# A change to a kernel

A Trainium2 kernel in Tile. Each change is traced through the code before it is run; then its result is given, and at the end why.

## The inputs

From the reference program:

~~~python
D_MODEL = 1024
BATCH = 1
SEQ = 256
DEPTH = 1
HEAD_DIM = 64
MOBA_HEADS = D_MODEL // 128
MOBA_WIDTH = MOBA_HEADS * HEAD_DIM
DIFF_HEADS = D_MODEL // 256
DIFF_QK_WIDTH = DIFF_HEADS * 2 * HEAD_DIM
DIFF_VDIM = 2 * HEAD_DIM
DIFF_WIDTH = DIFF_HEADS * DIFF_VDIM
MIX_WIDTH = MOBA_WIDTH + DIFF_WIDTH
IN_WIDTH = 4 * MOBA_WIDTH + 2 * DIFF_QK_WIDTH + 2 * DIFF_WIDTH
MOBA_BLOCK = 256
MOBA_TOPK = 3
MOBA_QCHUNK = 32
DIFF_QBLOCK = 128
NORM_EPS = 1e-6
NEG_INF = -1e30
kernel_name = "hymba_moba_diffattn_alibi_block"
_drawn_inputs = setup_inputs
def setup_inputs(seed: int = 0) -> dict:
    key = jax.random.key(seed)
    ks = jax.random.split(key, 13)
    f32 = jnp.float32
    nrm = lambda k, shape: jax.random.normal(k, shape, dtype=f32)
    return {
        "x": nrm(ks[0], (BATCH, SEQ, D_MODEL)),
        "norm_g": 1.0 + 0.02 * nrm(ks[1], (DEPTH, D_MODEL)),
        "w_in": nrm(ks[2], (DEPTH, D_MODEL, IN_WIDTH)) * D_MODEL ** -0.5,
        "moba_q_norm": 1.0 + 0.02 * nrm(ks[3], (DEPTH, HEAD_DIM)),
        "moba_k_norm": 1.0 + 0.02 * nrm(ks[4], (DEPTH, HEAD_DIM)),
        "diff_q_norm": 1.0 + 0.02 * nrm(ks[5], (DEPTH, HEAD_DIM)),
        "diff_k_norm": 1.0 + 0.02 * nrm(ks[6], (DEPTH, HEAD_DIM)),
        "lambda_q1": 0.1 * nrm(ks[7], (DEPTH, HEAD_DIM)),
        "lambda_k1": 0.1 * nrm(ks[8], (DEPTH, HEAD_DIM)),
        "lambda_q2": 0.1 * nrm(ks[9], (DEPTH, HEAD_DIM)),
        "lambda_k2": 0.1 * nrm(ks[10], (DEPTH, HEAD_DIM)),
        "diff_subln": 1.0 + 0.02 * nrm(ks[11], (DEPTH, DIFF_VDIM)),
        "w_out": nrm(ks[12], (DEPTH, MIX_WIDTH, D_MODEL)) * MIX_WIDTH ** -0.5,
    }
def setup_inputs(seed=0):
    import zlib
    import numpy as np
    out = dict(_drawn_inputs(seed))
    spreads = {}
    factors = {'norm_g': 4.009,
     'moba_q_norm': 8.0,
     'moba_k_norm': 8.0,
     'diff_q_norm': 8.0,
     'diff_k_norm': 8.0,
     'lambda_q1': 25.992,
     'lambda_k1': 40.624,
     'lambda_q2': 21.78,
     'lambda_k2': 32.977,
     'diff_subln': 24.467}
    for name, (base, spread) in spreads.items():
        noise = np.random.default_rng([zlib.crc32(name.encode()), seed]).standard_normal(out[name].shape)
        drawn = base * np.exp(spread * noise) if base else spread * noise
        out[name] = __import__('jax').numpy.asarray(drawn.astype(out[name].dtype))
    for name, factor in factors.items():
        out[name] = (out[name] * factor).astype(out[name].dtype)
    return out
~~~

## The kernel

This version passes the check below. Lines that stand in the diff are not repeated here, as marked.

~~~python
from contextlib import ExitStack
import concourse.bass as bass
import concourse.tile as tile
from concourse import mybir
from concourse.masks import make_identity
from concourse._compat import with_exitstack
F32 = mybir.dt.float32
F32R = mybir.dt.float32r
I32 = mybir.dt.int32
AF = mybir.ActivationFunctionType
ALU = mybir.AluOpType
AX = mybir.AxisListType
P = 128
S = 256
D = 1024
KT = D // P
EPS = 1e-6
NEG = -1e34
FLT_MAX = 3.4e38
# ... lines 20 to 25 stand in the diff
    tc: tile.TileContext,
    x: bass.AP,
    xw: bass.AP,
    w: bass.AP,
    small: bass.AP,
    lam: bass.AP,
    out: bass.AP,
):
    nc = tc.nc
    const = ctx.enter_context(tc.tile_pool(name="const", bufs=1))
    raw_pool = ctx.enter_context(tc.tile_pool(name="raw", bufs=3))
# ... lines 37 to 58 stand in the diff
    ident = const.tile([P, P], F32, name="ident")
    make_identity(nc, ident)
    dist = const.tile([P, S], F32, name="dist")
    nc.gpsimd.iota(dist, pattern=[[1, S]], base=-P, channel_multiplier=-1,
                   allow_small_or_imprecise_dtypes=True)
    nc.gpsimd.affine_select(out=dist, in_=dist, pattern=[[-1, S]], compare_op=ALU.is_ge,
                            fill=NEG, base=P, channel_multiplier=1)
    bias = []
    for h in range(8):
        b = const.tile([P, S], F32, name=f"bias{h}")
        nc.gpsimd.tensor_scalar(out=b, in0=dist, scalar1=2.0 ** -(h + 1), scalar2=None, op0=ALU.mult)
        bias.append(b)
    kbd = [const.tile([P, 4, 2, S], F32R, name=f"kbd{i}") for i in range(2)]
    for t in kbd:
        nc.gpsimd.memset(t[0:64, :, 1, :].bitcast(F32), 0.0)
        nc.gpsimd.memset(t[64:128, :, 0, :].bitcast(F32), 0.0)
    xhi = const.tile([P, KT, S], F32R, name="xhi")
    xlo = const.tile([P, KT, S], F32R, name="xlo")
    def split_x(kt):
        src = first[kt][:, 0:S]
# ... lines 79 to 89 stand in the diff
        nc.vector.tensor_tensor(out=a, in0=a, in1=y, op=ALU.mult)
        nc.vector.scalar_tensor_tensor(out=y, in0=a, scalar=N2, in1=y, op0=ALU.add, op1=ALU.mult)
        nc.vector.scalar_tensor_tensor(out=a, in0=m, scalar=-0.5, in1=y, op0=ALU.mult, op1=ALU.mult)
        nc.vector.tensor_tensor(out=a, in0=a, in1=y, op=ALU.mult)
        if c is not None:
            nc.vector.tensor_tensor(out=y, in0=y, in1=c, op=ALU.mult)
# ... lines 96 to 411 stand in the diff
    x = np.ascontiguousarray(f["x"][0])
    w_in, w_out = f["w_in"][0], f["w_out"][0]
# ... lines 414 to 424 stand in the diff
    arrays = {"x": x, "xw": xw, "w": np.concatenate(pieces, 0), "small": small, "lam": np.tile(lam, (P, 1))}
    return {k: np.ascontiguousarray(v) for k, v in arrays.items()}
def kernel(**inputs):
    import concourse.bacc as _bacc
    import concourse.tile as _tile
    from concourse.bass_utils import run_bass_kernel_spmd as _run
    arrays = _layout(inputs)
    nc = _bacc.Bacc("TRN2", target_bir_lowering=False, num_devices=1)
    args = [nc.dram_tensor(n, a.shape, mybir.dt.from_np(a.dtype), kind="ExternalInput").ap()
            for n, a in arrays.items()]
    args.append(nc.dram_tensor("out", (S, D), F32, kind="ExternalOutput").ap())
    with _tile.TileContext(nc) as tc:
        kernel_body(tc, *args)
    r = _run(nc, [arrays], core_ids=[0])
    return r.results[0]["out"].reshape(1, S, D)
~~~

## The check

Each version is built for the chip and then run in the instruction-level simulator with its race detector on. The run must end, and the outputs must be finite and agree with the reference within bounds. A version can fail by a data race, a semaphore race, a deadlock, NaN or inf, wrong values, a read of memory that it has not written, or a refusal by the build. The simulator fills memory that was never written with NaN and refuses most reads of bytes that still belong to an earlier tile. Tile gives a tile its slot at its first write; tiles of one tag take their slots in the order in which the code first writes them, while other ready work may be reordered; a deadlock over slots is found when the kernel is built.

## Change 1, to the kernel above

~~~diff
--- before.py
+++ after.py
@@ -20,6 +20,23 @@
 MAGIC = float(0x5F1FFFF9)
 N1, N2 = 0.703952253, 0.703952253 * 2.38924456
 LAMBDA_INIT = 0.2
+LOAD_AHEAD, SPLIT_AHEAD = 16, 8
+CHUNKS = ["mg", "dq", "dk", "mq", "mk", "dv", "mv", "dg"]
+GAIN = {"mq": 8, "mk": 9, "dq": 10, "dk": 11, "subln": 12}
+PASSES = ((0, 0), (0, 1), (1, 0))
+MAPS = ((0, 0, S), (1, S, S), (0, 2 * S, P), (1, 2 * S + P, P))
+PLAN = {
+    16: ["post dq"], 21: ["T dq"],
+    24: ["post dk"], 29: ["T dk"], 30: ["rb"],
+    32: ["post mq"], 33: ["S d0"], 36: ["S d1"], 38: ["T mq"],
+    39: ["S d2"],
+    40: ["post mk"], 42: ["S d3"],
+    46: ["T mk"],
+    48: ["post dv"], 49: ["AT d0"], 50: ["AV d0", "S m0"], 51: ["AT d1"], 52: ["AV d1", "norm d"],
+    53: ["S m1"], 55: ["AT m0"],
+    56: ["post mv", "S m2"], 57: ["T d"], 58: ["AV m0", "AT m1"], 59: ["S m3"], 60: ["AV m1"], 62: ["AT m2"], 63: ["AV m2"],
+    65: ["AT m3"], 66: ["AV m3", "mix m"], 70: ["T m"],
+}
 @with_exitstack
 def kernel_body(
     ctx: ExitStack,
@@ -37,22 +54,22 @@
     wsp = ctx.enter_context(tc.tile_pool(name="wsp", bufs=6))
     work = ctx.enter_context(tc.tile_pool(name="work", bufs=2))
     stat = ctx.enter_context(tc.tile_pool(name="stat", bufs=3))
-    ps_proj = ctx.enter_context(tc.tile_pool(name="ps_proj", bufs=4, space=bass.MemoryType.PSUM))
-    ps_att = ctx.enter_context(tc.tile_pool(name="ps_att", bufs=2, space=bass.MemoryType.PSUM))
+    psum = ctx.enter_context(tc.tile_pool(name="psum", bufs=8, space=bass.MemoryType.PSUM))
+    ctx.enter_context(tc.manual_schedule(engines={mybir.EngineType.PE}))
+    def bank(name):
+        return psum.tile([P, 512], F32, tag="ps", name=name)
+    def tile768(name):
+        return work.tile([P, 768], F32, tag="p768", bufs=8, name=name)
     sm = const.tile([P, 16], F32, name="sm")
     first = []
     for kt in range(KT):
-        t = work.tile([P, 768], F32, tag="p768", bufs=8, name="first")
+        t = tile768("first")
         nc.sync.dma_start(out=t, in_=xw[kt])
         first.append(t)
         if kt == 0:
             nc.sync.dma_start(out=sm, in_=small)
     xn = const.tile([P, 2, D], F32, name="xn")
-    for t in range(2):
-        nc.sync.dma_start(out=xn[:, t], in_=x[t * P:(t + 1) * P])
     lv = const.tile([P, 2, 2, 64], F32, name="lv")
-    PIECE = {"dq": (0, 1), "dk": (2, 3), "mq": (4, 5), "mk": (6, 7), "dv": (8, 9), "mv": (10, 11),
-             "dg": (12, 13), "o0m": (14,), "o0d": (15,), "o1m": (16,), "o1d": (17,)}
     warm = const.tile([P, 2], F32, name="warm")
     nc.vector.memset(warm, 0.0)
     nc.scalar.activation(out=warm, in_=warm, func=AF.Sigmoid)
@@ -79,11 +96,10 @@
         nc.scalar.activation(out=xhi[:, kt], in_=src, func=AF.Copy, scale=sm[:, kt:kt + 1])
         nc.vector.scalar_tensor_tensor(out=xlo[:, kt], in0=src, scalar=sm[:, kt:kt + 1],
                                        in1=xhi[:, kt].bitcast(F32), op0=ALU.mult, op1=ALU.subtract)
-    def rsqrt_scaled(m, n, c=None):
+    def rsqrt_scaled(m, n, c, f):
         y = stat.tile([P, n], F32, tag="ny", name="ny")
         a = stat.tile([P, n], F32, tag="na", name="na")
         q = stat.tile([P, n], F32, tag="nq", name="nq")
-        f = stat.tile([P, n], F32, tag="nf", name="nf")
         nc.vector.tensor_scalar(out=y.bitcast(I32), in0=m.bitcast(I32), scalar1=-0.5, scalar2=MAGIC,
                                 op0=ALU.mult, op1=ALU.add)
         nc.vector.scalar_tensor_tensor(out=a, in0=m, scalar=-N1, in1=y, op0=ALU.mult, op1=ALU.mult)
@@ -96,316 +112,331 @@
         nc.vector.tensor_scalar(out=q, in0=a, scalar1=1.5, scalar2=2.5, op0=ALU.mult, op1=ALU.add)
         nc.vector.tensor_tensor(out=q, in0=q, in1=a, op=ALU.mult)
         nc.vector.scalar_tensor_tensor(out=f, in0=q, scalar=1.875, in1=y, op0=ALU.add, op1=ALU.mult)
-        return f
     r = const.tile([P, 2], F32, name="r")
     r2 = const.tile([P, 2], F32, name="r2")
+    rk = const.tile([P, 2, 8], F32, name="rk")
     rq = const.tile([P, 2, 8], F32, name="rq")
-    rk = const.tile([P, 2, 8], F32, name="rk")
     rb = const.tile([P, S], F32, name="rb")
     def row_stats():
         ssx = const.tile([P, 4], F32, name="ssx")
         for t in range(2):
             for c in range(2):
-                junk = work.tile([P, 512], F32, tag="tmp", bufs=4, name="junk")
+                junk = tile768("junk")[:, 0:512]
                 nc.scalar.activation(out=junk, in_=xn[:, t, c * 512:(c + 1) * 512], func=AF.Square,
                                      accum_out=ssx[:, 2 * t + c:2 * t + c + 1])
         m = const.tile([P, 2], F32, name="mx")
         nc.vector.tensor_reduce(out=m, in_=ssx.rearrange("p (t c) -> p t c", c=2), axis=AX.X, op=ALU.add)
         nc.vector.tensor_scalar(out=m, in0=m, scalar1=1.0 / D, scalar2=EPS, op0=ALU.mult, op1=ALU.add)
-        nc.vector.tensor_copy(out=r, in_=rsqrt_scaled(m, 2))
+        rsqrt_scaled(m, 2, None, r)
         nc.vector.scalar_tensor_tensor(out=r2, in0=r, scalar=1.0 / 64, in1=r, op0=ALU.mult, op1=ALU.mult)
-        ps = ps_proj.tile([P, 512], F32, tag="proj", name="rb_ps")
-        for t in range(2):
-            nc.tensor.transpose(ps[:, t * P:(t + 1) * P], r[:, t:t + 1].to_broadcast([P, P]), ident)
-        nc.scalar.activation(out=rb, in_=ps[:, 0:S], func=AF.Copy)
         rbc = r.unsqueeze(2).to_broadcast([P, 2, 8])
         nc.vector.tensor_copy(out=rk, in_=rbc)
         nc.vector.tensor_scalar(out=rq, in0=rbc, scalar1=0.125, scalar2=None, op0=ALU.mult)
-    raws = {}
-    def load_w(name):
-        for i, pc in enumerate(PIECE[name]):
-            t = raw_pool.tile([P, 2048], F32, tag="raw", name=f"w_{name}{i}")
-            nc.sync.dma_start(out=t, in_=w[pc])
-            raws[name, i] = t
-    def split_w(src, half):
-        sl = src[:, half * 1024:(half + 1) * 1024]
+    def row_bcast():
+        ps = bank("rb_ps")
+        for t in range(2):
+            nc.tensor.transpose(ps[:, t * P:(t + 1) * P], r[:, t:t + 1].to_broadcast([P, P]), ident)
+        nc.scalar.activation(out=rb, in_=ps[:, 0:S], func=AF.Copy)
+    nlam = const.tile([P, 1], F32, name="nlam")
+    def lambdas():
+        nc.sync.dma_start(out=lv.rearrange("p a b d -> p (a b d)"), in_=lam)
+        lsum = const.tile([P, 2], F32, name="lsum")
+        lprod = const.tile([P, 2, 64], F32, name="lprod")
+        nc.vector.tensor_tensor(out=lprod, in0=lv[:, :, 0, :], in1=lv[:, :, 1, :], op=ALU.mult)
+        nc.vector.tensor_reduce(out=lsum, in_=lprod, axis=AX.X, op=ALU.add)
+        lexp = const.tile([P, 2], F32, name="lexp")
+        nc.scalar.activation(out=lexp, in_=lsum, func=AF.Exp)
+        nc.vector.scalar_tensor_tensor(out=nlam, in0=lexp[:, 1:2], scalar=LAMBDA_INIT, in1=lexp[:, 0:1],
+                                       op0=ALU.subtract, op1=ALU.subtract)
+    raws, pieces = {}, {}
+    def load_w(i):
+        t = raw_pool.tile([P, 2048], F32, tag="raw", name=f"w{i}")
+        nc.sync.dma_start(out=t, in_=w[i])
+        raws[i] = t
+    def split_w(i):
         hi = wsp.tile([P, 1024], F32R, tag="whi", name="whi")
         lo = wsp.tile([P, 1024], F32R, tag="wlo", name="wlo")
-        nc.scalar.activation(out=hi, in_=sl, func=AF.Copy)
-        nc.vector.tensor_tensor(out=lo, in0=sl, in1=hi.bitcast(F32), op=ALU.subtract)
-        return hi, lo
-    def proj_nat(name):
-        load_w(name)
-        acc = [ps_proj.tile([P, 512], F32, tag="proj", name=f"acc_{name}{t}") for t in range(2)]
-        for i in range(2):
-            for half in range(2):
-                hi, lo = split_w(raws[name, i], half)
-                for j in range(2):
-                    kt = i * 4 + half * 2 + j
-                    c = slice(j * 512, (j + 1) * 512)
-                    for t in range(2):
-                        ts = slice(t * P, (t + 1) * P)
-                        nc.tensor.matmul(acc[t], lhsT=xhi[:, kt, ts], rhs=hi[:, c], start=kt == 0, stop=False)
-                        nc.tensor.matmul(acc[t], lhsT=xhi[:, kt, ts], rhs=lo[:, c], start=False, stop=False)
-                        nc.tensor.matmul(acc[t], lhsT=xlo[:, kt, ts], rhs=hi[:, c], start=False,
-                                         stop=kt == KT - 1)
-        return acc
-    def proj_first():
-        big = [ps_att.tile([P, 1024], F32, tag="att", name=f"acc_first{t}") for t in range(2)]
-        acc = [big[m // 2][:, (m % 2) * 512:(m % 2) * 512 + S] for m in range(4)]
-        for i in range(KT // 2):
-            hi = wsp.tile([P, 1024], F32R, tag="whi", name="whi")
-            lo = wsp.tile([P, 1024], F32R, tag="wlo", name="wlo")
+        if i < 4:
             for j in range(2):
-                kt = 2 * i + j
-                split_x(kt)
-                src, o = first[kt][:, S:768], j * 512
-                nc.scalar.activation(out=hi[:, o:o + 512], in_=src, func=AF.Copy)
-                nc.vector.tensor_tensor(out=lo[:, o:o + 512], in0=src, in1=hi[:, o:o + 512].bitcast(F32),
-                                        op=ALU.subtract)
-                for m in range(4):
-                    c = slice(o + m * P, o + (m + 1) * P)
-                    nc.tensor.matmul(acc[m], lhsT=hi[:, c], rhs=xhi[:, kt], start=kt == 0, stop=False)
-                    nc.tensor.matmul(acc[m], lhsT=hi[:, c], rhs=xlo[:, kt], start=False, stop=False)
-                    nc.tensor.matmul(acc[m], lhsT=lo[:, c], rhs=xhi[:, kt], start=False, stop=kt == KT - 1)
-        return acc
-    def proj_T_m(name, m):
-        if m == 0:
-            load_w(name)
-        hi, lo = split_w(raws[name, m // 2], m % 2)
-        acc = ps_proj.tile([P, 512], F32, tag="proj", name=f"acc_{name}{m}")
-        for kt in range(KT):
+                src, o = first[2 * i + j][:, S:768], slice(j * 512, (j + 1) * 512)
+                split_x(2 * i + j)
+                nc.scalar.activation(out=hi[:, o], in_=src, func=AF.Copy)
+                nc.vector.tensor_tensor(out=lo[:, o], in0=src, in1=hi[:, o].bitcast(F32), op=ALU.subtract)
+        else:
+            h = (i % 2) * 1024
+            sl = raws[(i - 4) // 2][:, h:h + 1024]
+            nc.scalar.activation(out=hi, in_=sl, func=AF.Copy)
+            nc.vector.tensor_tensor(out=lo, in0=sl, in1=hi.bitcast(F32), op=ALU.subtract)
+        pieces[i] = (hi, lo)
+    acc = {}
+    def unit_nat(name, kt, piece):
+        if kt == 0:
+            acc[name] = [bank(f"acc_{name}{t}") for t in range(2)]
+        wp = pieces[piece]
+        c = slice((kt % 2) * 512, (kt % 2) * 512 + 512)
+        for t in range(2):
+            ts = slice(t * P, (t + 1) * P)
+            for i, (a, b) in enumerate(PASSES):
+                nc.tensor.matmul(acc[name][t], lhsT=(xhi, xlo)[a][:, kt, ts], rhs=wp[b][:, c],
+                                 start=kt == 0 and i == 0, stop=kt == KT - 1 and i == 2)
+    def unit_T(name, u, piece):
+        m, half = u // 2, u % 2
+        if half == 0:
+            acc[name, m] = bank(f"acc_{name}{m}")
+        wp = pieces[piece]
+        for kt in range(half * 4, half * 4 + 4):
             c = slice(kt * P, (kt + 1) * P)
-            nc.tensor.matmul(acc[:, 0:S], lhsT=hi[:, c], rhs=xhi[:, kt], start=kt == 0, stop=False)
-            nc.tensor.matmul(acc[:, 0:S], lhsT=hi[:, c], rhs=xlo[:, kt], start=False, stop=False)
-            nc.tensor.matmul(acc[:, 0:S], lhsT=lo[:, c], rhs=xhi[:, kt], start=False, stop=kt == KT - 1)
-        return acc[:, 0:S]
-    def qk_post(acc, gain, is_q):
+            for i, (a, b) in enumerate(PASSES):
+                nc.tensor.matmul(acc[name, m][:, 0:S], lhsT=wp[a][:, c], rhs=(xhi, xlo)[b][:, kt],
+                                 start=kt == 0 and i == 0, stop=kt == KT - 1 and i == 2)
+    def T_banks(nat):
+        res = []
+        for t in range(2):
+            ps = bank("T_ps")
+            for b in range(4):
+                nc.tensor.transpose(ps[:, b * P:(b + 1) * P], nat[t][:, b * P:(b + 1) * P], ident)
+            res.append(ps)
+        return res
+    nat, qk = {}, {}
+    def post_qk(name):
         ss = stat.tile([P, 2, 8], F32, tag="ss", name="ss")
+        m = stat.tile([P, 16], F32, tag="m", name="m")
         for t in range(2):
             sq = work.tile([P, 512], F32, tag="tmp", bufs=4, name="sq")
-            nc.scalar.activation(out=sq, in_=acc[t], func=AF.Square)
+            nc.scalar.activation(out=sq, in_=acc[name][t], func=AF.Square)
             nc.vector.tensor_reduce(out=ss[:, t], in_=sq.rearrange("p (h d) -> p h d", d=64), axis=AX.X,
                                     op=ALU.add)
-        m = stat.tile([P, 16], F32, tag="m", name="m")
-        for t in range(2):
             nc.vector.tensor_scalar(out=m[:, 8 * t:8 * t + 8], in0=ss[:, t], scalar1=r2[:, t:t + 1], scalar2=EPS,
                                     op0=ALU.mult, op1=ALU.add)
-        f = rsqrt_scaled(m, 16, (rq if is_q else rk).rearrange("p t h -> p (t h)"))
-        f = f.rearrange("p (t h) -> p t h", t=2)
-        ps = ps_att.tile([P, 1024], F32, tag="att", name="qkT_ps")
+        f = stat.tile([P, 16], F32, tag="f", name="f")
+        rsqrt_scaled(m, 16, (rq if name[1] == "q" else rk).rearrange("p t h -> p (t h)"), f)
+        nat[name] = []
         for t in range(2):
             qn = work.tile([P, 512], F32, tag="tmp", bufs=4, name="qn")
             nc.vector.tensor_tensor(out=qn.rearrange("p (h d) -> p h d", d=64),
-                                    in0=acc[t].rearrange("p (h d) -> p h d", d=64),
-                                    in1=f[:, t].unsqueeze(2).to_broadcast([P, 8, 64]), op=ALU.mult)
-            for pr in range(4):
-                nc.tensor.transpose(ps[:, pr * S + t * P:pr * S + (t + 1) * P], qn[:, pr * P:(pr + 1) * P], ident)
-        if is_q:
-            hi = work.tile([P, 4, S], F32R, tag="thi", name="qhi")
-            lo = work.tile([P, 4, S], F32R, tag="tlo", name="qlo")
-            nc.scalar.activation(out=hi.rearrange("p a b -> p (a b)"), in_=ps, func=AF.Copy, scale=gain)
-            nc.vector.scalar_tensor_tensor(out=lo.rearrange("p a b -> p (a b)"), in0=ps, scalar=gain,
-                                           in1=hi.rearrange("p a b -> p (a b)").bitcast(F32),
-                                           op0=ALU.mult, op1=ALU.subtract)
-            return hi, lo
-        for c in range(2):
-            rows = slice(c * 64, (c + 1) * 64)
-            src = ps[rows].rearrange("p (a b) -> p a b", a=4)
-            nc.scalar.activation(out=kbd[0][rows, :, c, :], in_=src, func=AF.Copy, scale=gain[rows])
-            nc.vector.scalar_tensor_tensor(out=kbd[1][rows, :, c, :], in0=src, scalar=gain[rows],
-                                           in1=kbd[0][rows, :, c, :].bitcast(F32),
-                                           op0=ALU.mult, op1=ALU.subtract)
-        return kbd
-    def v_post(acc):
-        hi = work.tile([P, 2, 512], F32R, tag="vhi", bufs=1, name="vhi")
-        lo = work.tile([P, 2, 512], F32R, tag="vlo", bufs=1, name="vlo")
-        for t in range(2):
-            nc.scalar.activation(out=hi[:, t], in_=acc[t], func=AF.Copy, scale=r[:, t:t + 1])
-            nc.vector.scalar_tensor_tensor(out=lo[:, t], in0=acc[t], scalar=r[:, t:t + 1],
-                                           in1=hi[:, t].bitcast(F32), op0=ALU.mult, op1=ALU.subtract)
-        return hi, lo
-    MAPS = [(0, 0, S), (1, S, S), (0, 2 * S, P), (1, 2 * S + P, P)]
-    def softmax_pair(pr, q, k, biases):
-        qhi, qlo = q
-        khi, klo = k
-        ps = ps_att.tile([P, 1024], F32, tag="att", name="s_ps")
-        for o, n, qs, ks in ((0, 512, slice(P, 2 * P), slice(0, S)), (512, 256, slice(0, P), slice(0, P))):
-            ops = ((qhi, khi), (qhi, klo), (qlo, khi))
-            for i, (a, b) in enumerate(ops):
-                nc.tensor.matmul(ps[:, o:o + n], lhsT=a[:, pr, qs], rhs=b[:, pr, :, ks],
+                                    in0=acc[name][t].rearrange("p (h d) -> p h d", d=64),
+                                    in1=f[:, 8 * t:8 * t + 8].unsqueeze(2).to_broadcast([P, 8, 64]), op=ALU.mult)
+            nat[name].append(qn)
+    def T_qk(name):
+        gain = sm[:, GAIN[name]:GAIN[name] + 1]
+        banks = T_banks(nat[name])
+        if name[1] == "q":
+            qk[name] = [work.tile([P, 4, S], F32R, tag=t, name=name) for t in ("thi", "tlo")]
+            rows = [(slice(0, P), [t for t in qk[name]])]
+        else:
+            qk[name] = kbd
+            rows = [(slice(c * 64, c * 64 + 64), [t[:, :, c] for t in kbd]) for c in range(2)]
+        for t in range(2):
+            ts = slice(t * P, (t + 1) * P)
+            for rs, (hi, lo) in rows:
+                src = banks[t][rs].rearrange("p (a b) -> p a b", a=4)
+                nc.scalar.activation(out=hi[rs, :, ts], in_=src, func=AF.Copy, scale=gain[rs])
+                nc.vector.scalar_tensor_tensor(out=lo[rs, :, ts], in0=src, scalar=gain[rs],
+                                               in1=hi[rs, :, ts].bitcast(F32), op0=ALU.mult, op1=ALU.subtract)
+    vv = {}
+    def post_v(name):
+        vv[name] = work.tile([P, 2, 512], F32, tag="v", name=name)
+        for t in range(2):
+            nc.scalar.activation(out=vv[name][:, t], in_=acc[name][t], func=AF.Copy, scale=r[:, t:t + 1])
+    probs, sums = {}, {}
+    def scores(g, pr):
+        qt, biases = ("dq", (bias[2 * pr + 1],) * 2) if g == "d" else ("mq", (bias[2 * pr], bias[2 * pr + 1]))
+        ps = [bank("s1_ps"), bank("s0_ps")]
+        for o, n, qs, ks in ((0, 512, slice(P, S), slice(0, S)), (1, 256, slice(0, P), slice(0, P))):
+            for i, (a, b) in enumerate(PASSES):
+                nc.tensor.matmul(ps[o][:, 0:n], lhsT=qk[qt][a][:, pr, qs], rhs=kbd[b][:, pr, :, ks],
                                  start=i == 0, stop=i == 2)
-        p = work.tile([P, 768], F32, tag="p768", bufs=8, name="p")
+        p = tile768("p")
         mx = stat.tile([P, 4], F32, tag="mx", name="nmax")
-        sm_ = stat.tile([P, 4], F32, tag="sums", name="sums")
+        sums[g, pr] = stat.tile([P, 4], F32, tag="sums", bufs=6, name="sums")
         for i, (c, o, n) in enumerate(MAPS):
-            nc.vector.tensor_tensor_reduce(out=p[:, o:o + n], in0=ps[:, o:o + n], in1=biases[c][:, S - n:],
-                                           scale=-1.0, scalar=3.0e38, op0=ALU.add, op1=ALU.min,
-                                           accum_out=mx[:, i:i + 1])
+            nc.vector.tensor_tensor_reduce(out=p[:, o:o + n], in0=ps[o // 512][:, o % 512:o % 512 + n],
+                                           in1=biases[c][:, S - n:], scale=-1.0, scalar=3.0e38,
+                                           op0=ALU.add, op1=ALU.min, accum_out=mx[:, i:i + 1])
         for i, (c, o, n) in enumerate(MAPS):
             nc.scalar.activation(out=p[:, o:o + n], in_=p[:, o:o + n], func=AF.Exp, scale=-1.0,
-                                 bias=mx[:, i:i + 1], accum_out=sm_[:, i:i + 1])
+                                 bias=mx[:, i:i + 1], accum_out=sums[g, pr][:, i:i + 1])
+        if g == "m":
+            for t in range(2):
+                nc.vector.reciprocal(out=mrs[:, t, 2 * pr:2 * pr + 2], in_=sums[g, pr][:, 2 - 2 * t:4 - 2 * t])
+            probs[g, pr] = [(p[:, h * S:(h + 1) * S], p[:, 512 + h * P:512 + (h + 1) * P]) for h in range(2)]
+            return
         rs = stat.tile([P, 4], F32, tag="rs", name="rs")
-        nc.vector.reciprocal(out=rs, in_=sm_)
-        return p, rs
-    def probs_T(heads):
-        ps = ps_att.tile([P, 1024], F32, tag="att", name="aT_ps")
-        for h, (a1, a0) in enumerate(heads):
-            nc.tensor.transpose(ps[:, h * S:h * S + P], a0, ident)
-            nc.tensor.transpose(ps[:, h * S + P:(h + 1) * S], a1[:, 0:P], ident)
-            nc.tensor.transpose(ps[:, 512 + h * P:512 + (h + 1) * P], a1[:, P:S], ident)
-        hi = work.tile([P, 768], F32R, tag="athi", name="athi")
-        lo = work.tile([P, 768], F32R, tag="atlo", name="atlo")
-        nc.scalar.activation(out=hi, in_=ps[:, 0:768], func=AF.Copy)
-        nc.vector.tensor_tensor(out=lo, in0=ps[:, 0:768], in1=hi.bitcast(F32), op=ALU.subtract)
-        return hi, lo
-    PASSES = ((0, 0), (0, 1), (1, 0))
-    mg_acc = proj_first()
-    row_stats()
-    gT = const.tile([P, 4, S], F32, name="gT")
-    for m in range(4):
-        nc.vector.tensor_tensor(out=gT[:, m], in0=mg_acc[m], in1=rb, op=ALU.mult)
-    for c in range(2):
-        sg = work.tile([P, 512], F32, tag="tmp", bufs=4, name="sg")
-        gv = gT.rearrange("p a b -> p (a b)")[:, c * 512:(c + 1) * 512]
-        nc.scalar.activation(out=sg, in_=gv, func=AF.Sigmoid)
-        nc.gpsimd.tensor_tensor(out=gv, in0=gv, in1=sg, op=ALU.mult)
-    nc.sync.dma_start(out=lv.rearrange("p a b d -> p (a b d)"), in_=lam)
-    lsum = const.tile([P, 2], F32, name="lsum")
-    lprod = const.tile([P, 2, 64], F32, name="lprod")
-    nc.vector.tensor_tensor(out=lprod, in0=lv[:, :, 0, :], in1=lv[:, :, 1, :], op=ALU.mult)
-    nc.vector.tensor_reduce(out=lsum, in_=lprod, axis=AX.X, op=ALU.add)
-    lexp = const.tile([P, 2], F32, name="lexp")
-    nc.scalar.activation(out=lexp, in_=lsum, func=AF.Exp)
-    nlam = const.tile([P, 1], F32, name="nlam")
-    nc.vector.scalar_tensor_tensor(out=nlam, in0=lexp[:, 1:2], scalar=LAMBDA_INIT, in1=lexp[:, 0:1],
-                                   op0=ALU.subtract, op1=ALU.subtract)
-    dq = qk_post(proj_nat("dq"), sm[:, 10:11], True)
-    dk = qk_post(proj_nat("dk"), sm[:, 11:12], False)
-    dA = []
-    for h in range(4):
-        if h % 2 == 0:
-            apair = work.tile([P, 768], F32, tag="p768", bufs=8, name="A")
-        sl = bias[2 * h + 1]
-        p, rs = softmax_pair(h, dq, dk, (sl, sl))
-        nr = stat.tile([P, 2], F32, tag="nr", name="nr")
-        nc.vector.tensor_tensor(out=nr, in0=rs.rearrange("p (a b) -> p a b", b=2)[:, :, 1],
-                                in1=nlam.to_broadcast([P, 2]), op=ALU.mult)
-        o = (h % 2) * 384
+        nc.vector.reciprocal(out=rs, in_=sums[g, pr])
+        rs2 = rs.rearrange("p (a b) -> p a b", b=2)
+        cf = stat.tile([P, 2], F32, tag="cf", name="cf")
+        nc.vector.scalar_tensor_tensor(out=cf, in0=rs2[:, :, 1], scalar=nlam,
+                                       in1=sums[g, pr].rearrange("p (a b) -> p a b", b=2)[:, :, 0],
+                                       op0=ALU.mult, op1=ALU.mult)
+        for t in range(2):
+            nc.vector.tensor_copy(out=drs[:, t, pr:pr + 1], in_=rs[:, 2 - 2 * t:3 - 2 * t])
+        if pr % 2 == 0:
+            probs[g, pr // 2] = []
+            probs["A"] = tile768("A")
+        o = (pr % 2) * 384
+        seg = []
         for i, (off, n) in enumerate(((0, S), (2 * S, P))):
-            nc.vector.tensor_scalar(out=p[:, off + n:off + 2 * n], in0=p[:, off + n:off + 2 * n],
-                                    scalar1=nr[:, i:i + 1], scalar2=None, op0=ALU.mult)
-            nc.vector.scalar_tensor_tensor(out=apair[:, o:o + n], in0=p[:, off:off + n],
-                                           scalar=rs[:, 2 * i:2 * i + 1], in1=p[:, off + n:off + 2 * n],
-                                           op0=ALU.mult, op1=ALU.add)
+            a = probs["A"][:, o:o + n]
+            nc.vector.scalar_tensor_tensor(out=a, in0=p[:, off + n:off + 2 * n], scalar=cf[:, i:i + 1],
+                                           in1=p[:, off:off + n], op0=ALU.mult, op1=ALU.add)
+            seg.append(a)
             o += n
-        dA.append((apair[:, (h % 2) * 384:(h % 2) * 384 + S], apair[:, (h % 2) * 384 + S:(h % 2) * 384 + 384]))
-    dv = v_post(proj_nat("dv"))
-    d_ps = None
-    for hp in range(2):
-        at = probs_T(dA[2 * hp:2 * hp + 2])
-        if d_ps is None:
-            d_ps = ps_att.tile([P, 1024], F32, tag="att", name="d_ps")
-        for hh in range(2):
-            h = 2 * hp + hh
-            c = slice(h * P, (h + 1) * P)
-            for t in range(2):
-                o = d_ps[:, t * 512 + h * P:t * 512 + (h + 1) * P]
-                blocks = [(0, hh * S + t * P)] + ([(1, 512 + hh * P)] if t else [])
-                for bi, (kt, off) in enumerate(blocks):
-                    for i, (ai, vi) in enumerate(PASSES):
-                        nc.tensor.matmul(o, lhsT=at[ai][:, off:off + P], rhs=dv[vi][:, kt, c],
-                                         start=bi == 0 and i == 0, stop=bi == len(blocks) - 1 and i == 2)
-    dss = stat.tile([P, 8], F32, tag="dss", name="dss")
-    for t in range(2):
-        sq = work.tile([P, 512], F32, tag="tmp", bufs=4, name="dsq")
-        nc.scalar.activation(out=sq, in_=d_ps[:, t * 512:(t + 1) * 512], func=AF.Square)
-        nc.vector.tensor_reduce(out=dss[:, 4 * t:4 * t + 4], in_=sq.rearrange("p (h d) -> p h d", d=P),
-                                axis=AX.X, op=ALU.add)
-    dm = stat.tile([P, 8], F32, tag="dm", name="dm")
-    nc.vector.tensor_scalar(out=dm, in0=dss, scalar1=1.0 / P, scalar2=EPS, op0=ALU.mult, op1=ALU.add)
-    dmc = stat.tile([P, 8], F32, tag="dmc", name="dmc")
-    nc.vector.tensor_scalar(out=dmc, in0=dm, scalar1=FLT_MAX, scalar2=None, op0=ALU.min)
-    fin = stat.tile([P, 8], F32, tag="fin", name="fin")
-    nc.vector.tensor_scalar(out=fin, in0=dm, scalar1=FLT_MAX, scalar2=1.0 - LAMBDA_INIT, op0=ALU.is_le,
-                            op1=ALU.mult)
-    df = rsqrt_scaled(dmc, 8, fin)
+        probs[g, pr // 2].append(tuple(seg))
+    pT = {}
+    def probs_T(g, hp):
+        ps = [bank("aT_ps"), bank("aT_ps")]
+        for h, (a1, a0) in enumerate(probs[g, hp]):
+            nc.tensor.transpose(ps[0][:, h * S:h * S + P], a0, ident)
+            nc.tensor.transpose(ps[0][:, h * S + P:(h + 1) * S], a1[:, 0:P], ident)
+            nc.tensor.transpose(ps[1][:, h * P:(h + 1) * P], a1[:, P:S], ident)
+        t = work.tile([P, 768], F32, tag="pT", bufs=3, name="pT")
+        nc.scalar.activation(out=t[:, 0:512], in_=ps[0], func=AF.Copy)
+        nc.vector.tensor_copy(out=t[:, 512:768], in_=ps[1][:, 0:256])
+        pT[g, hp] = t
+    o_ps = {}
+    def attend(g, hp):
+        if hp == 0:
+            o_ps[g] = [bank(f"{g}o_ps") for _ in range(2)]
+        n, v, at = (P, vv["dv"], pT[g, hp]) if g == "d" else (64, vv["mv"], pT[g, hp])
+        for t in range(2):
+            for hh in range(2):
+                c = slice((2 * hp + hh) * n, (2 * hp + hh + 1) * n)
+                nc.tensor.matmul(o_ps[g][t][:, c], lhsT=at[:, hh * S + t * P:hh * S + (t + 1) * P],
+                                 rhs=v[:, 0, c], start=True, stop=t == 0)
+                if t:
+                    nc.tensor.matmul(o_ps[g][t][:, c], lhsT=at[:, 512 + hh * P:512 + (hh + 1) * P],
+                                     rhs=v[:, 1, c], start=False, stop=True)
+    drs = const.tile([P, 2, 4], F32, name="drs")
+    mrs = const.tile([P, 2, 8], F32, name="mrs")
     dT = const.tile([P, 4, S], F32, name="dT")
-    dT_ps = ps_att.tile([P, 1024], F32, tag="att", name="dT_ps")
-    for t in range(2):
-        dn = work.tile([P, 512], F32, tag="tmp", bufs=4, name="dn")
-        nc.vector.tensor_tensor(out=dn.rearrange("p (h d) -> p h d", d=P),
-                                in0=d_ps[:, t * 512:(t + 1) * 512].rearrange("p (h d) -> p h d", d=P),
-                                in1=df[:, 4 * t:4 * t + 4].unsqueeze(2).to_broadcast([P, 4, P]), op=ALU.mult)
-        for h in range(4):
-            nc.tensor.transpose(dT_ps[:, h * S + t * P:h * S + (t + 1) * P], dn[:, h * P:(h + 1) * P], ident)
-    nc.scalar.activation(out=dT.rearrange("p a b -> p (a b)"), in_=dT_ps, func=AF.Copy, scale=sm[:, 12:13])
-    mq = qk_post(proj_nat("mq"), sm[:, 8:9], True)
-    mk = qk_post(proj_nat("mk"), sm[:, 9:10], False)
-    mP = []
-    for pr in range(4):
-        p, rs = softmax_pair(pr, mq, mk, (bias[2 * pr], bias[2 * pr + 1]))
-        for i, (c, o, n) in enumerate(MAPS):
-            nc.vector.tensor_scalar(out=p[:, o:o + n], in0=p[:, o:o + n], scalar1=rs[:, i:i + 1], scalar2=None,
-                                    op0=ALU.mult)
-        mP.append([(p[:, 0:S], p[:, 512:640]), (p[:, S:2 * S], p[:, 640:768])])
-    mv = v_post(proj_nat("mv"))
+    def norm_d():
+        ss = stat.tile([P, 2, 4], F32, tag="dss", name="dss")
+        for t in range(2):
+            sq = tile768("dsq")[:, 0:512]
+            nc.scalar.activation(out=sq, in_=o_ps["d"][t], func=AF.Square)
+            nc.vector.tensor_reduce(out=ss[:, t], in_=sq.rearrange("p (h d) -> p h d", d=P), axis=AX.X, op=ALU.add)
+        ssf, drf = ss.rearrange("p t h -> p (t h)"), drs.rearrange("p t h -> p (t h)")
+        m = stat.tile([P, 8], F32, tag="dm", name="dm")
+        mc = stat.tile([P, 8], F32, tag="dmc", name="dmc")
+        fin = stat.tile([P, 8], F32, tag="fin", name="fin")
+        f = stat.tile([P, 8], F32, tag="df", name="df")
+        nc.vector.tensor_tensor(out=m, in0=ssf, in1=drf, op=ALU.mult)
+        nc.vector.tensor_tensor(out=m, in0=m, in1=drf, op=ALU.mult)
+        nc.vector.tensor_scalar(out=m, in0=m, scalar1=1.0 / P, scalar2=EPS, op0=ALU.mult, op1=ALU.add)
+        nc.vector.tensor_scalar(out=mc, in0=m, scalar1=FLT_MAX, scalar2=None, op0=ALU.min)
+        nc.vector.tensor_scalar(out=fin, in0=m, scalar1=FLT_MAX, scalar2=1.0 - LAMBDA_INIT, op0=ALU.is_le,
+                                op1=ALU.mult)
+        nc.vector.tensor_tensor(out=fin, in0=fin, in1=drf, op=ALU.mult)
+        rsqrt_scaled(mc, 8, fin, f)
+        nat["d"] = []
+        for t in range(2):
+            dn = tile768("dn")[:, 0:512]
+            nc.vector.tensor_tensor(out=dn.rearrange("p (h d) -> p h d", d=P),
+                                    in0=o_ps["d"][t].rearrange("p (h d) -> p h d", d=P),
+                                    in1=f[:, 4 * t:4 * t + 4].unsqueeze(2).to_broadcast([P, 4, P]), op=ALU.mult)
+            nat["d"].append(dn)
+    def T_d():
+        for t, ps in enumerate(T_banks(nat["d"])):
+            nc.scalar.activation(out=dT[:, :, t * P:(t + 1) * P], in_=ps.rearrange("p (a b) -> p a b", a=4),
+                                 func=AF.Copy, scale=sm[:, GAIN["subln"]:GAIN["subln"] + 1])
+    gm = const.tile([P, 2, 512], F32, name="gm")
+    def gate_m():
+        for t in range(2):
+            sg = tile768("sg")[:, 0:512]
+            nc.scalar.activation(out=sg, in_=acc["mg"][t], func=AF.Sigmoid, scale=r[:, t:t + 1])
+            nc.vector.scalar_tensor_tensor(out=gm[:, t], in0=acc["mg"][t], scalar=r[:, t:t + 1], in1=sg,
+                                           op0=ALU.mult, op1=ALU.mult)
     mix = {}
-    mix["m"] = [work.tile([P, 4, S], F32R, tag=t, name="mixm") for t in ("thi", "tlo")]
-    for pr in range(4):
-        at = probs_T(mP[pr])
-        o_ps = ps_att.tile([P, 1024], F32, tag="att", name="o_ps")
-        o0 = o_ps[:, 0:512]
-        o1 = o0.rearrange("p (h q) -> p h q", h=2)[:, :, P:S]
-        c = slice(pr * P, (pr + 1) * P)
-        for i, (ai, vi) in enumerate(PASSES):
-            nc.tensor.matmul(o0, lhsT=mv[vi][:, 0, c], rhs=at[ai][:, 0:512], start=i == 0, stop=False)
-        for i, (ai, vi) in enumerate(PASSES):
-            nc.tensor.matmul(o1, lhsT=mv[vi][:, 1, c], rhs=at[ai][:, 512:768], start=False, stop=i == 2)
-        mm = work.tile([P, S], F32, tag="mm", bufs=4, name="mm")
-        for c in range(2):
-            rows = slice(c * 64, (c + 1) * 64)
-            nc.vector.tensor_tensor(out=mm[rows], in0=o_ps[rows, c * S:(c + 1) * S], in1=gT[rows, pr],
-                                    op=ALU.mult)
-        nc.scalar.activation(out=mix["m"][0][:, pr], in_=mm, func=AF.Copy)
-        nc.gpsimd.tensor_tensor(out=mix["m"][1][:, pr], in0=mm, in1=mix["m"][0][:, pr].bitcast(F32),
-                                op=ALU.subtract)
-    mix["d"] = [work.tile([P, 4, S], F32R, tag=t, name="mixd") for t in ("thi", "tlo")]
-    for h in range(4):
-        acc = proj_T_m("dg", h)
+    def mix_tiles(g):
+        mix[g] = [work.tile([P, 4, S], F32R, tag=t, name="mix" + g) for t in ("thi", "tlo")]
+    def mix_m():
+        nat["m"] = []
+        for t in range(2):
+            nc.gpsimd.tensor_tensor(out=gm[:, t].rearrange("p (h d) -> p h d", d=64),
+                                    in0=gm[:, t].rearrange("p (h d) -> p h d", d=64),
+                                    in1=mrs[:, t].unsqueeze(2).to_broadcast([P, 8, 64]), op=ALU.mult)
+            mn = tile768("mn")[:, 0:512]
+            nc.vector.tensor_tensor(out=mn, in0=o_ps["m"][t], in1=gm[:, t], op=ALU.mult)
+            nat["m"].append(mn)
+    def T_m():
+        mix_tiles("m")
+        for t, ps in enumerate(T_banks(nat["m"])):
+            ts = slice(t * P, (t + 1) * P)
+            src = ps.rearrange("p (a b) -> p a b", a=4)
+            hi, lo = mix["m"]
+            nc.scalar.activation(out=hi[:, :, ts], in_=src, func=AF.Copy)
+            nc.vector.tensor_tensor(out=lo[:, :, ts], in0=src, in1=hi[:, :, ts].bitcast(F32), op=ALU.subtract)
+    def gate_d(h):
+        if h == 0:
+            mix_tiles("d")
+        a = acc["dg", h][:, 0:S]
+        hi, lo = [t[:, h] for t in mix["d"]]
         z = work.tile([P, S], F32, tag="mm", bufs=4, name="z")
-        nc.vector.tensor_tensor(out=z, in0=acc, in1=rb, op=ALU.mult)
         sg = work.tile([P, S], F32, tag="mm", bufs=4, name="sgd")
+        nc.vector.tensor_tensor(out=z, in0=a, in1=rb, op=ALU.mult)
         nc.scalar.activation(out=sg, in_=z, func=AF.Sigmoid)
         nc.vector.tensor_tensor(out=z, in0=z, in1=dT[:, h], op=ALU.mult)
         nc.vector.tensor_tensor(out=z, in0=z, in1=sg, op=ALU.mult)
-        nc.scalar.activation(out=mix["d"][0][:, h], in_=z, func=AF.Copy)
-        nc.vector.tensor_tensor(out=mix["d"][1][:, h], in0=z, in1=mix["d"][0][:, h].bitcast(F32),
-                                op=ALU.subtract)
-    oacc = {(c, t): ps_proj.tile([P, 512], F32, tag="proj", name=f"oacc{c}{t}") for c in range(2) for t in range(2)}
-    order = [("m", 0), ("m", 1), ("d", 0), ("d", 1)]
-    for gi, (grp, c) in enumerate(order):
-        name = f"o{c}{grp}"
-        load_w(name)
-        for half in range(2):
-            hi, lo = split_w(raws[name, 0], half)
-            for j in range(2):
-                kt = half * 2 + j
-                cs = slice(j * 512, (j + 1) * 512)
-                first = gi < 2 and kt == 0
-                last = gi >= 2 and kt == 3
+        nc.scalar.activation(out=hi, in_=z, func=AF.Copy)
+        nc.gpsimd.tensor_tensor(out=lo, in0=z, in1=hi.bitcast(F32), op=ALU.subtract)
+    def unit_out(u, piece):
+        gi, kt = u // 4, u % 4
+        g, c = "ddmm"[gi], gi % 2
+        if gi < 2 and kt == 0:
+            acc["o", c] = [bank(f"oacc{c}{t}") for t in range(2)]
+        wp = pieces[piece]
+        cs = slice((kt % 2) * 512, (kt % 2) * 512 + 512)
+        for t in range(2):
+            ts = slice(t * P, (t + 1) * P)
+            for i, (a, b) in enumerate(PASSES):
+                nc.tensor.matmul(acc["o", c][t], lhsT=mix[g][a][:, kt, ts], rhs=wp[b][:, cs],
+                                 start=gi < 2 and kt == 0 and i == 0, stop=gi >= 2 and kt == 3 and i == 2)
+        if gi >= 2 and kt == 3:
+            for t in range(2):
+                o = tile768("o")[:, 0:512]
+                cs = slice(c * 512, (c + 1) * 512)
+                nc.vector.tensor_tensor(out=o, in0=acc["o", c][t], in1=xn[:, t, cs], op=ALU.add)
+                nc.sync.dma_start(out=out[t * P:(t + 1) * P, cs], in_=o)
+    def task(what):
+        kind, _, arg = what.partition(" ")
+        if kind == "post":
+            (post_v if arg[1] == "v" else post_qk)(arg)
+        elif kind == "T":
+            {"d": T_d, "m": T_m}.get(arg, lambda: T_qk(arg))()
+        elif kind == "S":
+            scores(arg[0], int(arg[1]))
+        elif kind == "AT":
+            probs_T(arg[0], int(arg[1]))
+        elif kind == "AV":
+            attend(arg[0], int(arg[1]))
+        else:
+            {"rb": row_bcast, "norm": norm_d, "mix": mix_m}[kind]()
+    NU = 8 * 8 + 16
+    done_l = done_s = 0
+    for u in range(NU):
+        while done_l < 18 and 8 + 4 * done_l <= u + LOAD_AHEAD:
+            load_w(done_l)
+            done_l += 1
+            if done_l == 1:
                 for t in range(2):
-                    ts = slice(t * P, (t + 1) * P)
-                    a = oacc[c, t]
-                    nc.tensor.matmul(a, lhsT=mix[grp][0][:, kt, ts], rhs=hi[:, cs], start=first, stop=False)
-                    nc.tensor.matmul(a, lhsT=mix[grp][0][:, kt, ts], rhs=lo[:, cs], start=False, stop=False)
-                    nc.tensor.matmul(a, lhsT=mix[grp][1][:, kt, ts], rhs=hi[:, cs], start=False, stop=last)
-        if gi >= 2:
-            for t in range(2):
-                o = work.tile([P, 512], F32, tag="tmp", bufs=4, name="o")
-                cs = slice(c * 512, (c + 1) * 512)
-                nc.vector.tensor_tensor(out=o, in0=oacc[c, t], in1=xn[:, t, cs], op=ALU.add)
-                nc.sync.dma_start(out=out[t * P:(t + 1) * P, cs], in_=o)
+                    nc.sync.dma_start(out=xn[:, t], in_=x[t * P:(t + 1) * P])
+        while done_s < NU // 2 and 2 * done_s <= u + SPLIT_AHEAD:
+            split_w(done_s)
+            done_s += 1
+        if u == 8:
+            row_stats()
+            gate_m()
+            lambdas()
+        for what in PLAN.get(u, ()):
+            task(what)
+        if u < 56:
+            unit_nat(CHUNKS[u // 8], u % 8, u // 2)
+        elif u < 64:
+            unit_T("dg", u - 56, u // 2)
+            if u % 2:
+                gate_d((u - 56) // 2)
+        else:
+            unit_out(u - 64, u // 2)
 def _layout(inputs):
     import numpy as np
     f = {k: np.asarray(v) for k, v in inputs.items()}
@@ -414,11 +445,12 @@
     col = {n: w_in[:, i * 512:(i + 1) * 512]
            for i, n in enumerate(["mq", "mk", "mv", "mg", "dq", "dk", "dv", "dg"])}
     xw = np.concatenate([x.T.reshape(KT, P, S), col["mg"].reshape(KT, P, 512)], 2)
-    pieces = [col[n].reshape(2, 4, P, 512).transpose(0, 2, 1, 3).reshape(2, P, 2048)
-              for n in ["dq", "dk", "mq", "mk", "dv", "mv"]]
+    pieces = [col[n].reshape(2, 4, P, 512).transpose(0, 2, 1, 3).reshape(2, P, 2048) for n in CHUNKS[1:-1]]
     pieces.append(col["dg"].reshape(KT, P, 2, 2, P).transpose(2, 1, 3, 0, 4).reshape(2, P, 2048))
-    pieces += [w_out[:, j * 512:(j + 1) * 512].reshape(2, 4, P, 512).transpose(0, 2, 1, 3).reshape(2, P, 2048)
-               for j in range(2)]
+    for half in (1, 0):
+        for j in range(2):
+            c = w_out[half * 512:(half + 1) * 512, j * 512:(j + 1) * 512]
+            pieces.append(c.reshape(4, P, 512).transpose(1, 0, 2).reshape(1, P, 2048))
     gain = [np.tile(f[n][0], 2) for n in ("moba_q_norm", "moba_k_norm", "diff_q_norm", "diff_k_norm")]
     small = np.concatenate([f["norm_g"][0].reshape(KT, P).T, np.stack(gain + [f["diff_subln"][0]] * 4, 1)], 1)
     lam = np.concatenate([f[n][0] for n in ("lambda_q1", "lambda_k1", "lambda_q2", "lambda_k2")])
~~~

### Trace

1. Hunks in order.
 - Constants: adds `PLAN`, `CHUNKS`, `PASSES`, `MAPS`, `LOAD_AHEAD`, `SPLIT_AHEAD`.
 - Pools: `ps_proj` and `ps_att` become one `psum` pool (8 slots, tag `ps`), and PE is put under `manual_schedule`. The `xn` loads move.
 - `rsqrt_scaled`: takes its output `f` from the caller.
 - Row statistics, `row_bcast`, `lambdas` and the load/split helpers become tasks.
 - Units: `unit_nat`, `unit_T`, `unit_out` work one k-slice or half at a time.
 - Attention: `post_qk`, `T_qk`, `post_v`, `scores`, `probs_T`, `attend`. V and the transposed probabilities become plain F32, and softmax division is deferred through `drs` and `mrs`.
 - `norm_d`, `gate_m`, `mix_m`, `T_m`, `gate_d`, and the driver loop over `NU = 80`.
 - `_layout`: weight order, and `w_out` cut by row half.

2. Weights, layout against use. `CHUNKS[1:-1]` is dq, dk, mq, mk, dv, mv, giving w0..w11; dg gives w12, w13; the four output pieces are w14..w17. Splits run 0..39, and `raws[(i - 4) // 2]` spans 0..17.
 - Unit 8 (dq, kt 0) uses piece 4, which is w0 half 0.
 - Unit 57 (dg, m 0, half 1) uses piece 28, w12 half 0, whose layout is kt by 128 columns; `c = slice(kt * P, ...)` fits.
 - Unit 64 uses piece 32, which is w14: `half` 1, j 0, the diff rows of `w_out`. `"ddmm"` starts with d, so these agree. Unit 79 uses piece 39, w17: half 0, j 1, m.

3. Can the raw slots (3) deadlock? w0..w2 load at u=0. w3 loads at u=4 and needs w0 free; its readers are splits 4 (u=0) and 5 (u=2). In general w_i is emitted at 4i-8 and the last reader of w_(i-3) at 4i-10. For w17 that is 60 against 58. For wsp (6), split i at 2i-8 needs piece i-6, last used by unit 2i-11. Both precede it in code.

4. PSUM slots: is there a point with more than eight banks whose release needs later PE work?
 - u=0: mg, 2 banks, read by `gate_m` at u=8 without PE help (`row_stats` now issues no PE work). u=8: dq, 2.
 - u=16: `post dq` reads dq, then dk opens. Each projection pair is read by its post before the next unit.
 - Score, T, rb and aT banks are drained by ScalarE or VectorE in the same task.
 - u=50: dv is drained at u=48; mv holds 2, `o_ps["d"]` 2, the m0 scores 2. `norm d` at 52 reads the d banks.
 - u=66: `o_ps["m"]` 2, oacc 2, and aT drained. u=70: oacc 4 and T m 2.
 The persistent count stays below eight, and every release comes from instructions already emitted, so code order is itself a valid schedule.

5. `p768` (8 slots). The eight `first` tiles are read by splits 0..3 at u=0, before the junk tiles at u=8. Then A0 lives to AT d0 (49) and A1 to AT d1 (51). p m0 lives 50 to 55, dn (two) 52 to 57, p m1 53 to 58, p m2 56 to 62, p m3 59 to 65, mn 66 to 70. At u=53 that is p m0, p m1 and two dn: four. No shortage.

6. `thi`/`tlo` (2 slots): dq (21 to S d3 at 42), mq (38 to S m3 at 59), mix d (first written at 57), mix m (70). mix d needs dq released, done at 42; mix m needs mq released, done at 59. `tmp` (4) holds at most two sq and two qn. `pT` (3): each is consumed by its AV before the third successor. `v` (2): one slot each for dv and mv.

7. Is `kbd` overwritten too early? dk is written at 29 and read by S d0..d3 (33..42); `T mk` at 46 overwrites, and S m0 is at 50. Code order is right and Tile tracks the write after read. `rows` selects plane c on partitions 64c..64c+63; the memset covers the opposite planes, which nothing else writes.

8. Producer before consumer, under each name. `T dq` 21 and `T dk` 29 precede S d0 33. `post dv` 48 precedes AV d0 50; `post mv` 56 precedes AV m0 58. `rb` is made at 30 and first read by `gate_d` at 57. `T d` at 57 is emitted ahead of `gate_d(0)`. `gate_d(3)` at 63 precedes unit 64; `T m` at 70 precedes unit 72. `drs`, `mrs`, `dT`, `gm` are bound before the loop. The `xn` DMAs are emitted at u=0, `row_stats` at u=8.

9. Scores: map offsets 0, 256, 512, 640 give banks 0, 0, 1, 1 and columns 0, 256, 0, 128, inside the written 512 and 256. aT bank 1 is read at 0:256, and two heads fill that.

10. `attend`: several groups share one bank. The Trainium skill's PSUM page says `first_mm` clears bits over the bank, not the data, so an open group would be damaged. For t=1, hh=0 the start matmul is followed directly by its accumulate on PE; hh=1 then starts with group 0 complete. PE completes matmuls in order by the TensorE page. Earlier results stay as data. By u=52 the d columns 4·128 = 512 are full; by 66 the m columns 8·64 = 512. lhsT offset hh·256 + t·128 picks a0 for t=0 and a1 block 0 for t=1, and 512 + hh·128 is a1 block 1.

11. Deferred division. `cf` = nlam · sum0 / sum1, and A = p0 + cf·p1 equals sum0 times the normalised difference. `drs[:, t, pr]` takes rs index 2 for t=0 and 0 for t=1, the map-0 entries. `m` is multiplied by drs twice, and `fin` once, so f·o is the same value. `mrs` takes sums 2:4 for t=0 and 0:2 for t=1, in head order. Correct algebra.

12. Overflow: large lambda factors may make the squares infinite. Here o is bigger by sum0, between 1 and 256. In the arithmetic alone, the infinity passes through positive drs, is capped by `FLT_MAX`, and zeroes `fin`, as the reference's rsqrt would. It differs only if lambda falls in a narrow window near 1e17 to 1e19, or near the end of the fp32 range. With norm gains of 8, scores spread widely and sum0 is mostly near 1. Which lambda the seed draws cannot be computed here, so a small risk stays.

13. Operand legality. Vector ops take one PSUM input with SBUF (`gm`, `bias`, `hi`, `xn`). GpSimd's `tensor_tensor` calls touch only `gm`, `mrs`, z, hi, lo, all SBUF. F32 matmuls pair F32 with F32. `gate_m` uses r per row in natural layout, then T_m transposes to channel-first, matching mix's kt index. SBUF changes: gT goes for gm, athi/atlo 12 KiB go for pT 9 KiB, vhi/vlo 8 KiB for v 8 KiB, so there is no growth of note.

14. Weighing: no certain fault. The riskiest new access is the one-tag PSUM rotation under fixed PE order, closed by `norm d` at 52 and by every evacuation being emitted in its own task. Remaining doubts are the deferred scale near overflow and the unseen behaviour of `manual_schedule`. The forecast is that the version passes.

Verdict before the run: it passes the check (chance of passing: 87 in 100).

### Result

The version passed the check.

## Why change 1 passed

A near version read memory that it had not written, or went out of bounds:

~~~text
RuntimeError: Attempt to read data for sbuf tensor dT_140 (id: 40) accessed memory that's uninitialized
~~~

From that version to this one:

~~~diff
--- before.py
+++ after.py
@@ -35,5 +35,5 @@
     48: ["post dv"], 49: ["AT d0"], 50: ["AV d0", "S m0"], 51: ["AT d1"], 52: ["AV d1", "norm d"],
     53: ["S m1"], 55: ["AT m0"],
-    56: ["post mv", "S m2"], 58: ["AV m0", "AT m1", "T d"], 59: ["S m3"], 60: ["AV m1"], 62: ["AT m2"], 63: ["AV m2"],
+    56: ["post mv", "S m2"], 57: ["T d"], 58: ["AV m0", "AT m1"], 59: ["S m3"], 60: ["AV m1"], 62: ["AT m2"], 63: ["AV m2"],
     65: ["AT m3"], 66: ["AV m3", "mix m"], 70: ["T m"],
 }
~~~

The easiest place to break is the emission order of `dT`. `T_d` writes all four head planes, and `gate_d` reads one of them with `in1=dT[:, h]`. In the loop, `task(what)` runs before the unit, and `gate_d((u - 56) // 2)` follows `unit_T` on odd u. So `gate_d(0)` is emitted at u = 57.

The line `57: ["T d"]` puts the write ahead of that read in the same trip. `norm d` at 52 has already produced `nat["d"]`. Tile then orders the `gate_d` multiply after both ScalarE writes.

The near version listed `"T d"` at 58. There `gate_d(0)` was emitted one trip earlier than any write of `dT`, so no producer existed to wait for. The message, an uninitialized read of `dT_140`, fits that: likely the `dT[:, 0]` operand of `gate_d(0)`. Later heads, at 59, 61 and 63, come after 58 and would have been served. Moving that one entry is the whole difference.

The rule is that a read emitted before its write has no dependency to hold it back. It follows from the code order, and the message confirms it.

On a chip. No chip run of this version is shown, and a pass in the simulator leaves that open.

The trace in hindsight. The forecast was right. Step 8 decided it: "`T d` at 57 is emitted ahead of `gate_d(0)`" holds, since u = 57 is the first odd u of the dg units. Recounted and agreeing: raw loads at 4i-8 against last splits at 4i-10, wsp at 2i-8 against 2i-11, four `p768` tiles at u = 53, 512 columns filled in each `o_ps` bank.

Step 14 named the PSUM rotation as the riskiest access; the near version broke instead at the `dT` order that step 8 closed in a clause. The pass settles, for this check's inputs, the doubts on `manual_schedule`, a guess about unseen builder behaviour, and on overflow in step 12, a guess about the lambda drawn.

To carry over. When a change moves work into a table of steps run inside a loop, compute for each persistent tile the trip of its first write and of its first read, including whether tasks precede units within one trip.
